# A change to a kernel

A Trainium2 kernel in raw Bass. Each change is traced through the code before it is run; then its result is given, and at the end why.

## The inputs

From the reference program:

~~~python
D_MODEL = 1024
BATCH = 1
SEQ = 256
DEPTH = 2
CHUNK = 64
POOL_WIDTH = D_MODEL // 4
POOL_WINDOWS = (2, 4, 8, 16)
POOL_GROUPS = len(POOL_WINDOWS)
POOL_GROUP_DIM = POOL_WIDTH // POOL_GROUPS
CONV_WIDTH = D_MODEL // 4
CONV_KERNEL = 31
ATTN_HEADS = 8
HEAD_DIM = 64
ATTN_WIDTH = ATTN_HEADS * HEAD_DIM
N_BRANCH = 3
Q_BLOCK = 128
D_FF = 2816
N_EXPERTS = 8
TOP_K = 2
D_FF_EXPERT = 3584
EPS = 1e-6
N_DENSE = (DEPTH + 1) // 2
N_MOE = DEPTH // 2
OFF_POOL = 0
OFF_CONV = OFF_POOL + POOL_WIDTH
OFF_Q = OFF_CONV + 2 * CONV_WIDTH
OFF_K = OFF_Q + ATTN_WIDTH
OFF_V = OFF_K + ATTN_WIDTH
OFF_F = OFF_V + ATTN_WIDTH
OFF_G = OFF_F + ATTN_HEADS
IN_COLS = OFF_G + N_BRANCH * D_MODEL
kernel_name = "hybrid_pool_conv_fox_moe_trunk"
_drawn_inputs = setup_inputs
def setup_inputs(seed: int = 0) -> dict:
    key = jax.random.key(seed)
    ks = jax.random.split(key, 32)
    L, D = DEPTH, D_MODEL
    nrm = lambda k, shape, fan_in: jax.random.normal(k, shape, jnp.float32) * (fan_in ** -0.5)
    gain = lambda k, shape: 1.0 + 0.05 * jax.random.normal(k, shape, jnp.float32)
    small = lambda k, shape: 0.02 * jax.random.normal(k, shape, jnp.float32)
    return {
        "x": jax.random.normal(ks[0], (BATCH, SEQ, D), jnp.float32),
        "g_mix": gain(ks[1], (L, D)),
        "w_in": nrm(ks[2], (L, D, IN_COLS), D),
        "b_gate": small(ks[3], (L, N_BRANCH * D)),
        "b_forget": jax.random.uniform(ks[4], (L, ATTN_HEADS), jnp.float32, 1.0, 6.0),
        "pool_w": nrm(ks[5], (L, POOL_GROUPS, POOL_GROUP_DIM, POOL_GROUP_DIM), POOL_GROUP_DIM),
        "pool_scale": gain(ks[6], (L, POOL_WIDTH)),
        "conv_w": nrm(ks[7], (L, CONV_KERNEL, CONV_WIDTH), CONV_KERNEL),
        "conv_b": small(ks[8], (L, CONV_WIDTH)),
        "conv_ln_g": gain(ks[9], (L, CONV_WIDTH)),
        "conv_ln_b": small(ks[10], (L, CONV_WIDTH)),
        "q_norm_g": gain(ks[11], (L, HEAD_DIM)),
        "k_norm_g": gain(ks[12], (L, HEAD_DIM)),
        "w_br_pool": nrm(ks[13], (L, POOL_WIDTH, D), POOL_WIDTH),
        "w_br_conv": nrm(ks[14], (L, CONV_WIDTH, D), CONV_WIDTH),
        "w_br_attn": nrm(ks[15], (L, ATTN_WIDTH, D), ATTN_WIDTH),
        "w_out": nrm(ks[16], (L, D, D), D),
        "g_ffn": gain(ks[17], (L, D)),
        "ffn_w1": nrm(ks[18], (N_DENSE, D, D_FF), D),
        "ffn_w3": nrm(ks[19], (N_DENSE, D, D_FF), D),
        "ffn_w2": nrm(ks[20], (N_DENSE, D_FF, D), D_FF),
        "router_w": nrm(ks[21], (N_MOE, D, N_EXPERTS), D),
        "exp_w1": nrm(ks[22], (N_MOE, N_EXPERTS, D, D_FF_EXPERT), D),
        "exp_w3": nrm(ks[23], (N_MOE, N_EXPERTS, D, D_FF_EXPERT), D),
        "exp_w2": nrm(ks[24], (N_MOE, N_EXPERTS, D_FF_EXPERT, D), D_FF_EXPERT),
    }
def setup_inputs(seed=0):
    import zlib
    import numpy as np
    out = dict(_drawn_inputs(seed))
    spreads = {}
    factors = {'b_gate': 2.678, 'conv_ln_b': 2.748, 'k_norm_g': 3.007}
    for name, (base, spread) in spreads.items():
        noise = np.random.default_rng([zlib.crc32(name.encode()), seed]).standard_normal(out[name].shape)
        drawn = base * np.exp(spread * noise) if base else spread * noise
        out[name] = __import__('jax').numpy.asarray(drawn.astype(out[name].dtype))
    for name, factor in factors.items():
        out[name] = (out[name] * factor).astype(out[name].dtype)
    return out
~~~

## The kernel

This version passes the check below. Parts that the changes do not touch are left out, as marked.

~~~python
from contextlib import ExitStack
import numpy as np
import concourse.bass as bass
from concourse import mybir
F32 = mybir.dt.float32
F32R = mybir.dt.float32r
I32 = mybir.dt.int32
U32 = mybir.dt.uint32
ALU = mybir.AluOpType
ACT = mybir.ActivationFunctionType
AX_X = mybir.AxisListType.X
P = 128
D = 1024
KC = D // P
S = 256
TT = S // P
# ... lines 17 to 27 left out
EXTRA_JOBS = 3
# ... lines 29 to 79 left out
def trunk(nc, xt, consts, params, w_in, w_br_pool, w_br_conv, w_br_attn, w_out,
          ffn_w1, ffn_w3, ffn_w2, exp_w1, exp_w3, exp_w2, out):
    with ExitStack() as ctx:
# ... lines 83 to 167 left out
        tmp8 = sb("tmp8", [P, TT, 8])
        cnt = sb("cnt", [P, 6, 8])
        over = sb("over", [P, EXTRA_JOBS, 8])
        jobs = sb("jobs", [P, 3, TT, 12])
# ... lines 172 to 232 left out
        def _(sp):
# ... lines 234 to 291 left out
            njobs = sp.value_load(jobi[0:1, 12:13], min_val=EXPERTS, max_val=EXPERTS + EXTRA_JOBS)
# ... lines 293 to 300 left out
        def _(pool):
            for l in range(DEPTH):
# ... lines 303 to 306 left out
                for m in range(4):
                    pool.wait_ge(s["unit_used_dve"], len(DVE_UNITS) * l + DVE_UNITS.index(25 + m) + 1)
                    dst = hf[:, 2 * m:2 * m + 2, :]
                    nc.gpsimd.tensor_tensor(dst, dst, gate[:, 8 + 2 * m:8 + 2 * m + 2, :],
                                            ALU.add).then_inc(s["two_merged"], 1)
# ... lines 312 to 318 left out
        def _(act):
# ... lines 320 to 508 left out
            def experts():
# ... lines 510 to 586 left out
                njobs = act.value_load(jobi[0:1, 12:13], min_val=EXPERTS, max_val=EXPERTS + EXTRA_JOBS)
# ... lines 588 to 612 left out
        def _(dve):
            steps = [0]
            def step(ins):
                ins.then_inc(s["dve_step"], 1)
                steps[0] += 1
            def stepped():
                dve.wait_ge(s["dve_step"], steps[0])
# ... lines 620 to 622 left out
            def norm(nn):
# ... lines 624 to 631 left out
                for k in range(KC):
                    if nn == 0 and k == 4:
                        small_low(0)
                    nc.vector.scalar_tensor_tensor(
                        out=hf[:, k, :], in0=xT[:, k, :], scalar=A(nn // 2, (A_GMIX, A_GFFN)[nn % 2] + k),
                        in1=rinv[:, 0:S], op0=ALU.mult, op1=ALU.mult).then_inc(s["norm_h"], 1)
# ... lines 638 to 640 left out
            def x_scaled_low(nn, m):
                dve.wait_ge(s["xg_high"], 4 * nn + m + 1)
                for k in (2 * m, 2 * m + 1):
                    ins = nc.vector.scalar_tensor_tensor(
                        out=yL[:, k, :], in0=xT[:, k, :], scalar=A(nn // 2, (A_GMIX, A_GFFN)[nn % 2] + k),
                        in1=yH[:, k, :].bitcast(F32), op0=ALU.mult, op1=ALU.subtract)
                ins.then_inc(s["xg_low"], 1)
            def mixer(l):
# ... lines 649 to 652 left out
                step(nc.vector.memset(zp[:, :, 0:PAD], 0.0))
# ... lines 654 to 657 left out
                def run_taps(n):
                    for c, k in taps[tapped[0]:tapped[0] + n]:
                        tapped[0] += 1
                        w = A(l, A_CONVW + c * TAPS + k)
                        if k == 0:
                            step(nc.vector.tensor_scalar(cv[:, c, :], zp[:, c, 0:S], w, A(l, A_CONVB + c), ALU.mult, ALU.add))
                            continue
                        dve.wait_ge(s["dve_step"], steps[0] - (k < TAPS - 1))
                        ins = nc.vector.scalar_tensor_tensor(out=cv[:, c, :], in0=zp[:, c, k:k + S], scalar=w,
                                                             in1=cv[:, c, :], op0=ALU.mult, op1=ALU.add)
                        if k < TAPS - 1:
                            step(ins)
                        else:
                            ins.then_inc(s["ln_taps"], 1)
                def head_max(h):
                    dve.wait_ge(s["scores"], 8 * l + h + 1)
                    for t, (a, z) in enumerate(((0, 128), (128, 384))):
                        nc.vector.tensor_reduce(negmax[:, h % 2, t:t + 1], bank[4 + h % 2][:, a:z], AX_X, ALU.max,
                                                negate=True).then_inc(s["max_done"], 1)
                def head_norm(h):
                    dve.wait_ge(s["exp_done"], 2 * (8 * l + h) + 2)
                    step(nc.vector.reciprocal(pinv[:, h % 2, :], psum_[:, h % 2, :]))
                    stepped()
                    for t, (a, z) in enumerate(((0, 128), (128, 384))):
                        nc.vector.tensor_scalar(prob[:, h % 2, a:z], prob[:, h % 2, a:z], pinv[:, h % 2, t:t + 1],
                                                None, ALU.mult).then_inc(s["prob_done"], 1)
                def branch(u):
# ... lines 685 to 689 left out
                    ins = nc.vector.scalar_tensor_tensor(out=to, in0=g, scalar=1.0, in1=fold(bank[UNIT_BANK[u]][:], 2),
                                                         op0=ALU.add, op1=ALU.mult)
                    ins.then_inc(s["unit_used_dve"], 1)
                    if br == 2:
                        dve.wait_ge(s["unit_used_dve"], len(DVE_UNITS) * l + DVE_UNITS.index(u) + 1)
                        dve.wait_ge(s["two_merged"], 4 * l + m + 1)
                        nc.vector.tensor_tensor(dst, dst, g, ALU.add).then_inc(s["merged"], 1)
                def residual(u):
                    m = u - 33
                    unit_ready(dve, l, u)
                    if m == 0:
                        step(nc.vector.tensor_tensor(xT[:, 1, :], xT[:, 1, :], bank[4][:, S:2 * S], ALU.add))
                        stepped()
                        nc.vector.tensor_tensor(xT[:, 0, :], xT[:, 0, :], bank[UNIT_BANK[u]][:, 0:S],
                                                ALU.add).then_inc(s["unit_used_dve"], 1)
                        return
                    nc.vector.tensor_tensor(xT[:, 2 * m:2 * m + 2, :], xT[:, 2 * m:2 * m + 2, :],
                                            fold(bank[UNIT_BANK[u]][:], 2), ALU.add).then_inc(s["unit_used_dve"], 1)
                def merged_low(m):
                    dve.wait_ge(s["merged_high"], 4 * l + m + 1)
                    nc.vector.scalar_tensor_tensor(
                        out=hL[:, 2 * m:2 * m + 2, :], in0=hf[:, 2 * m:2 * m + 2, :], scalar=0.5,
                        in1=hH[:, 2 * m:2 * m + 2, :].bitcast(F32), op0=ALU.mult,
# ... lines 713 to 717 left out
                for n in range(3, MIX_PIECES):
# ... lines 719 to 721 left out
                    if n == 14:
                        dve.wait_ge(s["pool_lin"], l + 1)
                        for c in range(2):
                            ins = nc.vector.tensor_scalar(yf[:, c, :], bank[3][:, c * S:c * S + S], A(l, A_PSCALE + c),
                                                          None, ALU.mult)
# ... lines 727 to 735 left out
                    if n == 20:
                        dve.wait_ge(s["ln_mean"], l + 1)
                        for c in range(CONVC):
                            nc.vector.scalar_tensor_tensor(out=cv[:, c, :], in0=bank[3][:, 0:S], scalar=-1.0 / 256,
                                                           in1=cv[:, c, :], op0=ALU.mult, op1=ALU.add).then_inc(s["ln_zc"], 1)
                    if n == 22:
                        dve.wait_ge(s["ln_root"], l + 1)
                        step(nc.vector.reciprocal(rinv[:, 0:S], rt[:, 0:S]))
                        stepped()
                        for c in range(CONVC):
                            step(nc.vector.scalar_tensor_tensor(out=cv[:, c, :], in0=cv[:, c, :], scalar=A(l, A_LNG + c),
                                                                in1=rinv[:, 0:S], op0=ALU.mult, op1=ALU.mult))
                        stepped()
                        for c in range(CONVC):
                            nc.vector.tensor_scalar(cv[:, c, :], cv[:, c, :], A(l, A_LNB + c), None,
                                                    ALU.add).then_inc(s["ln_v"], 1)
                    if n == 23:
                        y_low_attn(2)
                        dve.wait_ge(s["ln_th"], l + 1)
                        step(nc.vector.scalar_tensor_tensor(out=cs[:], in0=cs[:], scalar=1.0, in1=cv[:],
                                                            op0=ALU.add, op1=ALU.mult))
                        stepped()
                        nc.vector.tensor_scalar(yf[:], cs[:], 0.5, None, ALU.mult).then_inc(s["y_full"], 1)
# ... lines 759 to 779 left out
                    if n == 5:
                        dve.wait_ge(s["f_logits"], l + 1)
                        step(nc.vector.tensor_tensor(
                            fg[:, 0, :].rearrange("p (t h) -> p t h", t=TT), bank[3][:, 256:272].rearrange("p (t h) -> p t h", t=TT),
                            A(l, A_BF, 8).unsqueeze(1).to_broadcast([P, TT, HEADS]), ALU.add))
                        stepped()
                        nc.vector.scalar_tensor_tensor(out=fg[:, 1, :], in0=fg[:, 0, :], scalar=-1.0, in1=fg[:, 0, :],
                                                       op0=ALU.mult, op1=ALU.max).then_inc(s["f_soft"], 1)
                        nc.vector.tensor_scalar(fg[:, 4, :], fg[:, 0, :], 0.0, None, ALU.min).then_inc(s["f_soft"], 1)
                    split_low(dve, b + n)
                    if n == 6:
                        dve.wait_ge(s["unit_used_act"], len(ACT_UNITS) * l + ACT_UNITS.index(3) + 1)
                        step(nc.vector.tensor_scalar(cs[:], cs[:], 0.5, 0.5, ALU.mult, ALU.add))
                        stepped()
                        nc.vector.tensor_tensor(zp[:, :, PAD:], cs[:], fold(bank[UNIT_BANK[2]][:], 2),
                                                ALU.mult).then_inc(s["unit_used_dve"], 1)
                        dve.wait_ge(s["unit_used_dve"], len(DVE_UNITS) * l + 1)
                    if 8 <= n <= 11:
                        u = n - 4
                        dve.wait_ge(s["qk_root"], 4 * l + u - P_Q + 1)
                        step(nc.vector.reciprocal(rinv[:], rt[:]))
                        stepped()
                        nc.vector.scalar_tensor_tensor(
                            out=qk[:, 2 * (u - P_Q):2 * (u - P_Q) + 2, :], in0=fold(bank[UNIT_BANK[u]][:], 2),
                            scalar=A(l, A_QG if u < P_K else A_KG), in1=fold(rinv[:], 2),
                            op0=ALU.mult, op1=ALU.mult).then_inc(s["unit_used_dve"], 1)
                    if n == 9:
# ... lines 807 to 812 left out
                        nc.vector.tensor_tensor(sel8[:], ident[:, 0:8], ident[:, 32:40],
                                                ALU.add).then_inc(s["head_rows"], 1)
# ... lines 815 to 829 left out
            def dense():
                norm(1)
                def block_steps(par_, before, last=False, first=False):
                    if last:
                        dve.wait_ge(s["d_low"], before)
                    if first:
                        both = rinv[:, 0:S].unsqueeze(1).to_broadcast([P, 2, S])
                        dve.wait_ge(s["used"], DENSE0 + 2)
                        for m, b in enumerate((0, 2)):
                            at = slice(m * S, m * S + S)
                            nc.vector.tensor_tensor(sl[:, at], bank[b][:, at], rinv[:, 0:S], ALU.mult).then_inc(s["d_scaled"], 1)
                        split_low(dve, DENSE0 + 3)
                        dve.wait_ge(s["d_silu"], 1)
                        step(nc.vector.tensor_tensor(fold(gu[:], 2), fold(gu[:], 2), both, ALU.mult))
                        stepped()
                        step(nc.vector.tensor_tensor(gu[:, 0:S], gu[:, 0:S], bank[0][:, S:2 * S], ALU.mult))
                        stepped()
                        nc.vector.tensor_tensor(gu[:, S:2 * S], gu[:, S:2 * S], bank[2][:, 0:S], ALU.mult).then_inc(s["d_mult"], 1)
                    else:
                        dve.wait_ge(s["d_silu"], before + 1)
                        nc.vector.tensor_tensor(gu[:], sl[:], bank[2 + par_][:], ALU.mult).then_inc(s["d_mult"], 1)
# ... lines 851 to 856 left out
                        if not (first and u == 0):
                            split_low(dve, c, i)
                            split_low(dve, c + 1, i)
                        block_steps(u, i * 2 + u, first=first and u == 0)
                        split_low(dve, c + 2, i)
                pair(0, first=True)
                with dve.Fori(1, (DENSE_BLOCKS - 1) // 2) as i:
                    pair(i)
                split_low(dve, DENSE0 + DENSE_PIECES - 1)
                block_steps(0, DENSE_BLOCKS - 1, last=True)
                split_low(dve, BASE[1])
                for m in range(4):
                    if m < 3:
                        dve.wait_ge(s["d_y"], m + 1)
                    else:
                        dve.wait_ge(s["used"], BASE[1])
                    nc.vector.tensor_tensor(xT[:, 2 * m:2 * m + 2, :], xT[:, 2 * m:2 * m + 2, :], fold(bank[4 + m][:], 2),
                                            ALU.add).then_inc(s["d_res"], 1)
                    if m:
                        x_scaled_low(2, m - 1)
                x_scaled_low(2, 3)
                split_low(dve, BASE[1] + 1)
                split_low(dve, BASE[1] + 2)
                dve.wait_ge(s["d_res"], 4)
            def ht_low(f):
                t, half_ = GROUPS[f]
                cols = slice(512 * half_, 512 * half_ + 512)
                dve.wait_ge(s["ht_high"], f + 1)
                nc.vector.scalar_tensor_tensor(out=htL[:, t, cols], in0=bank[XG_BANKS[f]][:], scalar=rtok[:, t:t + 1],
                                               in1=htH[:, t, cols].bitcast(F32), op0=ALU.mult,
                                               op1=ALU.subtract).then_inc(s["ht_low"], 1)
            def route():
                iota8 = C(C_IOTA)[:, 0:8]
                step(nc.vector.memset(jobs[:], 0.0))
                step(nc.vector.memset(jobf[:], 0.0))
                dve.wait_ge(s["f_raw"], 3)
                nc.vector.tensor_copy(f8, bank[7][0:8, S:2 * S]).then_inc(s["f_copied"], 1)
                dve.wait_ge(s["norm_root"], 4)
                nc.vector.reciprocal(rtok, root2).then_inc(s["norm_step"], 1)
                dve.wait_ge(s["norm_step"], 4)
                dve.wait_ge(s["r_logits"], 1)
                for t in range(TT):
                    step(nc.vector.tensor_scalar(lg[:, t, :], bank[7][:, 8 * t:8 * t + 8], rtok[:, t:t + 1], None, ALU.mult))
                stepped()
                for t in range(TT):
                    step(nc.vector.max(top[:, t, :], lg[:, t, :]))
                stepped()
                for t in range(TT):
                    step(nc.vector.max_index(topi[:, t, :], top[:, t, :], lg[:, t, :]))
                nc.vector.tensor_tensor(wt[:, 0, :], top[:, :, 1], top[:, :, 0], ALU.subtract).then_inc(s["r_lg"], 1)
                stepped()
                step(nc.vector.tensor_copy(topf[:], topi[:]))
                stepped()
                for t in range(TT):
                    for a in range(2):
                        step(nc.vector.tensor_scalar(pick[:, a, t, :], iota8, topf[:, t, a:a + 1], None, ALU.is_equal))
                stepped()
                sel = jobs[:, 0, :, 0:8]
                nc.vector.tensor_tensor(sel, pick[:, 0], pick[:, 1], ALU.add).then_inc(s["r_pick"], 1)
                ht_low(0)
                ht_low(1)
                dve.wait_ge(s["r_rank"], 1)
                nc.vector.tensor_copy(jobs[:, 1, :, 0:8], bank[7][:, 32:48].rearrange("p (t e) -> p t e", t=TT)).then_inc(s["tables"], 1)
                step(nc.vector.tensor_copy(cnt[:, 0, :], bank[7][:, 64:72]))
                dve.wait_ge(s["tables"], 1)
                make_perm(0, perm, 0)
                ht_low(2)
                ht_low(3)
            def job_weights():
                dve.wait_ge(s["r_exp"], 1)
                step(nc.vector.tensor_scalar(wt[:, 2, :], wt[:, 1, :], 1.0, None, ALU.add))
                stepped()
                step(nc.vector.reciprocal(wt[:, 3, :], wt[:, 2, :]))
                stepped()
                step(nc.vector.tensor_tensor(wt[:, 2, :], wt[:, 1, :], wt[:, 3, :], ALU.mult))
                stepped()
                for t in range(TT):
                    step(nc.vector.tensor_scalar(tmp8[:, t, :], pick[:, 1, t, :], wt[:, 2, t:t + 1], None, ALU.mult))
                stepped()
                for t in range(TT):
# ... lines 937 to 944 stand in the diff
                step(nc.vector.tensor_tensor(cnt[:, 2, :], cnt[:, 1, :], cnt[:, 4, :], ALU.mult))
                stepped()
                step(nc.vector.max(cnt[:, 3, :], cnt[:, 2, :]))
                step(nc.vector.tensor_reduce(cnt[:, 5, 0:1], cnt[:, 1, :], AX_X, ALU.add))
                stepped()
                for k in range(EXTRA_JOBS):
# ... lines 951 to 963 stand in the diff
                step(nc.vector.tensor_scalar(jobf[:, 12:13], cnt[:, 5, 0:1], float(EXPERTS), None, ALU.add))
                stepped()
                step(nc.vector.tensor_scalar(jobf[:, 8:8 + EXTRA_JOBS], jobf[:, 8:8 + EXTRA_JOBS], float(EXPERTS - 1), None, ALU.min))
                stepped()
                nc.vector.tensor_copy(jobi[:], jobf[:]).then_inc(s["jobs_ready"], 1)
            def make_perm(q, dst, j):
                for t in range(TT):
                    nc.vector.tensor_scalar(dst[:, t, :], C(C_IOTA), jobs[:, 1, t, bass.ds(j, 1)], jobs[:, q, t, bass.ds(j, 1)],
                                            ALU.is_equal, ALU.mult).then_inc(s["m_perm"], 1)
            def add_rows(count, q):
                dve.wait_ge(s["m_comb"], count + q + 1)
                dst = xacc[:, q // 2, 512 * (q % 2):512 * (q % 2) + 512]
# ... lines 976 to 981 stand in the diff
                    nc.vector.tensor_tensor(guE[:, 512 * a:512 * a + 512], slE[:, 512 * a:512 * a + 512], bank[(1, 6)[a]][:],
                                            ALU.mult).then_inc(s["m_mult"], 1)
                def t_low(count, a):
                    dve.wait_ge(s["m_high"], count)
                    ge = slice(512 * a, 512 * a + 512)
                    nc.vector.tensor_tensor(geL[:, ge], bank[TURN_BANKS[a]][:], geH[:, ge].bitcast(F32),
                                            ALU.subtract).then_inc(s["m_low"], 1)
                def y_low(j):
                    for h in range(2):
                        dve.wait_ge(s["m_yhigh"], j * 2 + (h + 1))
                        nc.vector.scalar_tensor_tensor(
                            out=ysL[:, 512 * h:512 * h + 512], in0=bank[2 + h][:], scalar=gslot[:],
                            in1=ysH[:, 512 * h:512 * h + 512].bitcast(F32), op0=ALU.mult,
                            op1=ALU.subtract).then_inc(s["m_ylow"], 1)
                def job(j):
                    r0, c = j * EXP_BLOCKS, MOE0
                    for k in range(3 if isinstance(j, int) else 0, 4):
                        split_low(dve, c + k, r0)
                    if not isinstance(j, int):
                        y_low(j)
                    c += 4
                    split_low(dve, c, r0)
                    mult(r0 + 1, j * JOB_PIECES + (MOE0 + 4), 0)
                    if isinstance(j, int):
                        dve.wait_ge(s["x_copied"], 4)
                    add_rows(j * 4, 0)
                    split_low(dve, c + 1, r0)
                    for i in range(WIDE):
                        for k in range(0 if i else 2, 6):
                            split_low(dve, c + k, r0)
                            if i == 0 and k == 2:
                                add_rows(j * 4, 1)
                            elif i == 0 and k == 4:
                                add_rows(j * 4, 2)
                            elif i == 1 and k == 1:
                                add_rows(j * 4, 3)
                        for a in range(2 if i else 1):
                            t_low(r0 + (2 * i + a if i else 1), a)
                        for k in range(6, 10):
                            split_low(dve, c + k, r0)
                        for a in range(2):
                            mult(r0 + (2 * i + 2 + a), j * JOB_PIECES + (c + 8), a)
                        if i:
                            split_low(dve, c + 10, r0)
                        if isinstance(j, int) and i == 0:
                            job_weights()
                        if i == 1:
                            make_perm(0, perm, j + 1)
                            make_perm(0, permC, j)
                            nc.vector.tensor_copy(gcol[:].unsqueeze(2), jobs[:, 2, :, bass.ds(j, 1)]).then_inc(s["m_gate"], 1)
# ... lines 1032 to 1039 stand in the diff
                    for a in range(2):
                        t_low(r0 + 2 * WIDE + a, a)
                    split_low(dve, c + 2, r0)
                    split_low(dve, c + 3, r0)
                job(0)
                dve.wait_ge(s["jobs_ready"], 1)
                njobs = dve.value_load(jobi[0:1, 12:13], min_val=EXPERTS, max_val=EXPERTS + EXTRA_JOBS)
                with dve.Fori(1, njobs) as j:
                    job(j)
                y_low(njobs)
                for q in range(4):
                    add_rows(njobs * 4, q)
            nc.vector.memset(warm, 1.0).then_inc(s["ones_set"], 1)
            nc.vector.memset(ones[:], 1.0).then_inc(s["ones_set"], 1)
            nc.vector.memset(wh[5][:, 0:512].bitcast(F32), 0.0).then_inc(s["ones_set"], 1)
            dve.wait_ge(s["gains_in"], 16)
            for m in range(4):
                if m == 2:
                    dve.wait_ge(s["first_high"], 1)
                    nc.vector.tensor_tensor(wl[0][:, 0:PIECE // 2], raw[0][:, 0:PIECE // 2], wh[0][:, 0:PIECE // 2].bitcast(F32),
                                            ALU.subtract).then_inc(s["first_low"], 1)
                dve.wait_ge(x_in[m], 16)
                x_scaled_low(0, m)
            dve.wait_ge(s["high_done"], 1)
            nc.vector.tensor_tensor(wl[0][:, PIECE // 2:], raw[0][:, PIECE // 2:], wh[0][:, PIECE // 2:].bitcast(F32),
                                    ALU.subtract).then_inc(s["split_done"], 1)
            split_low(dve, 1)
            split_low(dve, 2)
            for l in range(DEPTH):
                if l:
                    small_low(l)
                mixer(l)
                dense() if l == 0 else experts()
        @block.tensor
        def _(pe):
            def keep_awake(count, b, lhs, rhs):
                for i in range(count):
                    pe.matmul(bank[b][:], lhs, rhs, start=True, stop=True)
            def norm_stats(nn, m):
                pe.wait_ge(s["squares"], 4 * nn + m + 1)
                for k in (2 * m, 2 * m + 1):
                    ins = pe.matmul(bank[3][:, 0:S], ones[:], hf[:, k, :], start=k == 0, stop=k == KC - 1)
                if m == 3:
                    ins.then_inc(s["norm_stats"], 1)
            def small_h(dst, at, nn):
                terms = []
                for k in range(KC):
                    if k % 2 == 0:
                        pe.wait_ge(s["h_low_done"], 4 * nn + k // 2 + 1)
                    terms = [(wfH[:, at + 8 * k:at + 8 * k + P], wfL[:, at + 8 * k:at + 8 * k + P], hH[:, k, :], hL[:, k, :])]
                    ins = products(pe, dst, terms, start=k == 0, stop=k == KC - 1)
                ins.then_inc(s["f_raw"], 1)
            def small_turn(b, at, count, name):
                pe.wait_ge(s["f_copied"], count)
                for t in range(TT):
                    ins = pe.transpose(bank[b][:, at + 8 * t:at + 8 * t + 8], f8[:, t * P:t * P + P], C(C_IDENT)[0:8, 0:8])
                ins.then_inc(s[name], 1)
            def bank_free(l, u):
                v = UNIT_BEFORE[u]
                if v is not None:
                    who, name = (ACT_UNITS, "unit_used_act") if v in ACT_UNITS else (DVE_UNITS, "unit_used_dve")
                    pe.wait_ge(s[name], len(who) * l + who.index(v) + 1)
            def channel_unit(l, u, H, L, act_h, act_l, columns, between=None):
                bank_free(l, u)
                K = H.shape[1]
                for m in range(2):
                    if m and between:
                        between()
                    c0 = columns + m * P
                    for k in range(K):
                        ins = products(pe, bank[UNIT_BANK[u]][:, m * S:m * S + S], [
                            (H[:, k, c0:c0 + P], L[:, k, c0:c0 + P], act_h[:, k, :], act_l[:, k, :])],
                            start=k == 0, stop=k == K - 1)
                ins.then_inc(s["used" if UNIT_LAST[u] else "unit_part"], 1)
            def logits(k):
                if k % 2 == 0:
                    pe.wait_ge(s["xg_low"], 12 + k // 2 + 1)
                at = 64 + 8 * k
                return products(pe, bank[7][:, S:2 * S], [
                    (wfH[:, at:at + P], wfL[:, at:at + P], yH[:, k, :], yL[:, k, :])], start=k == 0, stop=k == KC - 1)
# ... lines 1120 to 1139 left out
            def mixer(l):
# ... lines 1141 to 1201 left out
                def head_scores(h):
# ... lines 1203 to 1214 left out
                    pe.matmul(B[:, 0:384], sel8[:, h:h + 1].to_broadcast([P, P]), crow[:], start=True, stop=False)
# ... lines 1216 to 1357 left out
            def experts():
# ... lines 1359 to 1373 left out
                sel = [jobs[:, 0, t, 0:8] for t in range(TT)]
# ... lines 1375 to 1482 left out
                njobs = pe.value_load(jobi[0:1, 12:13], min_val=EXPERTS, max_val=EXPERTS + EXTRA_JOBS)
# ... lines 1484 to 1549 left out
~~~

## The check

Each version is built for the chip and then run in the instruction-level simulator with its race detector on. The run must end, and the outputs must be finite and agree with the reference within bounds. A version can fail by a data race, a semaphore race, a deadlock, NaN or inf, wrong values, a read of memory that it has not written, or a refusal by the build. The simulator fills memory that was never written with NaN and refuses most reads of bytes that still belong to an earlier tile.

## Change 1, to the kernel above

~~~diff
--- before.py
+++ after.py
@@ -937,8 +937,16 @@
                     step(nc.vector.scalar_tensor_tensor(out=jobs[:, 2, t, 0:8], in0=pick[:, 0, t, :], scalar=wt[:, 3, t:t + 1],
                                                         in1=tmp8[:, t, :], op0=ALU.mult, op1=ALU.add))
                 stepped()
-            def job_extras():
+            def extra_columns(q):
+                for k in range(EXTRA_JOBS):
+                    step(nc.vector.tensor_tensor(tmp8[:], jobs[:, q, :, 0:8],
+                                                 over[:, k, :].unsqueeze(1).to_broadcast([P, TT, 8]), ALU.mult))
+                    stepped()
+                    step(nc.vector.tensor_reduce(jobs[:, q, :, 8 + k:9 + k], tmp8[:], AX_X, ALU.add))
+                    stepped()
+            def job_counts():
                 iota8 = C(C_IOTA)[:, 0:8]
+                stepped()
                 step(nc.vector.tensor_scalar(cnt[:, 1, :], cnt[:, 0, :], P + 0.5, None, ALU.is_gt))
                 step(nc.vector.tensor_scalar(cnt[:, 4, :], iota8, -1.0, 16.0, ALU.mult, ALU.add))
                 stepped()
@@ -951,13 +959,8 @@
                     step(nc.vector.scalar_tensor_tensor(out=over[:, k, :], in0=cnt[:, 2, :], scalar=cnt[:, 3, k:k + 1],
                                                         in1=cnt[:, 1, :], op0=ALU.is_equal, op1=ALU.mult))
                 stepped()
-                for k in range(EXTRA_JOBS):
-                    for q in range(3):
-                        step(nc.vector.tensor_tensor(tmp8[:], jobs[:, q, :, 0:8],
-                                                     over[:, k, :].unsqueeze(1).to_broadcast([P, TT, 8]), ALU.mult))
-                        stepped()
-                        step(nc.vector.tensor_reduce(jobs[:, q, :, 8 + k:9 + k], tmp8[:], AX_X, ALU.add))
-                        stepped()
+                for q in range(2):
+                    extra_columns(q)
                 step(nc.vector.tensor_scalar(jobs[:, 1, :, 8:8 + EXTRA_JOBS], jobs[:, 1, :, 8:8 + EXTRA_JOBS], -float(P), None, ALU.add))
                 step(nc.vector.tensor_copy(jobf[:, 0:8], iota8))
                 step(nc.vector.tensor_scalar(jobf[:, 8:8 + EXTRA_JOBS], cnt[:, 3, 0:EXTRA_JOBS], -1.0, 16.0, ALU.mult, ALU.add))
@@ -976,6 +979,8 @@
                 nc.vector.tensor_tensor(dst, dst, bank[COMBINE_BANKS[q]][:], ALU.add).then_inc(s["m_add"], 1)
             def experts():
                 route()
+                job_counts()
+                stepped()
                 def mult(count, up_done, a):
                     dve.wait_ge(s["used"], up_done)
                     dve.wait_ge(s["m_silu"], count)
@@ -1032,8 +1037,7 @@
                         if i:
                             split_low(dve, c + 11, r0)
                         if isinstance(j, int) and i == 1:
-                            job_extras()
-                            stepped()
+                            extra_columns(2)
                         c += 12 if i else 10
                     split_low(dve, c, r0)
                     split_low(dve, c + 1, r0)
~~~

### Trace

1. Hunks in order.
 - Hunk 1: `extra_columns(q)` is split out. It touches `tmp8`, `jobs[:, q]`, `over` and `dve_step`. `job_extras` becomes `job_counts` with a `stepped()` at its head.
 - Hunk 2: the inner k/q double loop becomes `for q in range(2): extra_columns(q)`, covering table rows 0 and 1 only.
 - Hunk 3: `job_counts()` and `stepped()` run right after `route()`, ahead of `job(0)`. This moves the `cnt`, `over`, `jobf` and `jobi` writes and the `jobs_ready` increment.
 - Hunk 4: in job 0 at i == 1, `job_extras(); stepped()` is replaced by `extra_columns(2)`.

2. Is `cnt[:, 0, :]` landed before `job_counts` reads it? It is written in `route` by `step(nc.vector.tensor_copy(cnt[:, 0, :], bank[7][:, 64:72]))`. The Trainium skill says that VectorE's DRAIN does not make a same-engine read-after-write safe, so a wait is needed. The new head `stepped()` waits for `dve_step >= steps[0]`, and that count includes the copy. `make_perm` and `ht_low` add no steps after it. The wait covers the copy exactly.

3. Inside `job_counts`:
 - `cnt[:, 1]` and `cnt[:, 4]` are steps, then `stepped()`, then `cnt[:, 2] = cnt1*cnt4`, then `stepped()`.
 - `cnt[:, 3]` by `max` and `cnt[:, 5, 0:1]` by the reduce follow, then `stepped()`.
 - The three `over[:, k]` writes come next, then `stepped()`.
 Beside the constant `iota8`, the only table this chain takes in is `cnt[:, 0]`. No routing weight enters it, so running it before `job_weights` changes no value.

4. `extra_columns(0)` reads `jobs[:, 0, :, 0:8]`. Does anything order the write of `sel`? It carries `.then_inc(s["r_pick"], 1)` and is not a step, so no `stepped()` covers it. `route` later waits on `r_rank >= 1` before copying the ranks. The rank product on TensorE takes `sel = [jobs[:, 0, t, 0:8] ...]` as an operand, though its own wait on `r_pick` is in omitted lines. The unchanged `make_perm(0, perm, 0)` in `route` reads the same row 0 after that `r_rank` wait, and so does the new reader. The chain is pick, rank product, `r_rank`. The printed lines give no other path, and none that breaks.

5. `extra_columns(1)` reads `jobs[:, 1, :, 0:8]`, written by the copy with `.then_inc(s["tables"], 1)`. `dve.wait_ge(s["tables"], 1)` stands in `route` before `make_perm`, so the read is ordered explicitly.

6. Hand run of `extra_columns(0)`.
 - k=0: `tmp8 = jobs[:,0,:,0:8] * over[:,0]`, wait, reduce to `[P, TT, 1]` at column 8, wait.
 - k=1: `tmp8` is rewritten only after the earlier reduce was waited for; the result goes to column 9.
 - k=2: column 10.
 The q=1 call does the same. The old order was k outer and q inner, and each (k, q) result depends only on columns 0 to 7 and `over`, so the order is immaterial. The `-float(P)` shift of row 1 follows the last wait and is applied once.

7. Could the new early writes to columns 8 to 10 collide with a reader of `jobs`? TensorE's `sel` stops at column 7. The preceding `make_perm(0, perm, 0)` reads column 0 of rows 0 and 1, at element offsets 0 and 12 within each row. The writes land at 8..10 and 20..22, so the bytes are disjoint. The memset of `jobs` is a step whose completion was waited for several times in `route`. Column 11 stays zero from it, as before.

8. `tmp8` is also used by `job_weights`, which runs at i == 0 of job 0. `extra_columns` ends on a wait after its last reduce, so that reuse is clean. `job_weights` ends with `stepped()` after `jobs[:, 2, t, 0:8]`, and `extra_columns(2)` at i == 1 then reads finished gates. Row 2 is thus reduced after it is written, which is the dependency the split must keep. `over` is written once and still holds its masks at that point.

9. Who reads row 2's extra columns? The copy to `gcol` uses `jobs[:, 2, :, bass.ds(j, 1)]`. In job 0 it reads column 0, before `extra_columns(2)` in program order and away from columns 8..10. In the `Fori`, j=1..7 reads base columns, and j=8 is the first extra one. `extra_columns(2)` closes with its own `stepped()`, so dropping the trailing call loses nothing.

10. `make_perm(0, perm, j + 1)` with j=7 reads column 8 of rows 0 and 1, written long before. At the last possible job j=10 it reads column 11, which is inside 12 and zero. Its indices are unchanged.

11. `jobs_ready` now rises before job 0. Can an engine proceed too early? The printed value loads take `jobi[0:1, 12:13]`, and the increment sits on `nc.vector.tensor_copy(jobi[:], jobf[:])`, the only printed write of `jobi`. The `jobf` chain before it is: columns 0:8 and 8:11, column 12, `stepped()`, the `min`, `stepped()`. The published data is complete. The waits in the SP, ScalarE and TensorE streams are in omitted lines. What the signal no longer implies is that VectorE reached i == 1 of job 0, and in particular that row 2 is finished. The printed row 2 readers (`gcol`, the extra reduce) are all on VectorE, and weight pieces and banks go by their own counters (`used`, `m_silu`, `m_add`). No printed consumer leans on the late position.

12. Does `jobs_ready` reach 1 exactly once? `job_counts()` is called once, and `experts()` only for l == 1. The wait after `job(0)` is simply already met.

13. Could the earlier block stall? It waits only on `dve_step`, raised by VectorE's own preceding instructions. The other engines wait a little longer for job 0's `split_low` work, with no cycle since the block needs nothing from them. The step counter stays consistent: all calls are outside the `Fori` loops, and job(j) with a register j reaches neither `job_weights` nor `extra_columns`. Each wait names the full total from one engine, so no alternative increment can meet it.

14. Names and operands: `extra_columns`, `job_counts` and `iota8` are defined before use. The second `stepped()` after `job_counts()` repeats a satisfied wait. The operands are the same SBUF fp32 patterns as in the old loop, with no new buffer.

15. Weighing. No fault was followed to a failure. The riskiest new access is the early read of `jobs[:, 0:2, :, 0:8]` and `cnt[:, 0]`, closed by the `r_rank` and `tables` waits in `route` and by the new head `stepped()`. The residual risk is an omitted stream that relied on the late `jobs_ready`. The forecast is that the version will pass.

Verdict before the run: it passes the check (chance of passing: 91 in 100).

### Result

The version passed the check. It also gave the right result on a Trainium2 chip.

## Why change 1 passed

A near version failed with a data race:

~~~text
RaceCondition: Single-core race (core 0)
READ(cnt) without proper synchronization with prior op WRITE(cnt) which is DVE instruction #551, but this READ is only synchronized with DVE instructions through #550.
Prior Instruction I-2694 : DVE TensorCopy out=[dt.float32@cnt_set:[[48, 128], [1, 8]]] in=[dt.float32@bank7_set+64:[[512, 128], [1, 8]]]  update:S[dve_step]++1
[cut]
~~~

From that version to this one:

~~~diff
--- before.py
+++ after.py
@@ -947,4 +947,5 @@
             def job_counts():
                 iota8 = C(C_IOTA)[:, 0:8]
+                stepped()
                 step(nc.vector.tensor_scalar(cnt[:, 1, :], cnt[:, 0, :], P + 0.5, None, ALU.is_gt))
                 step(nc.vector.tensor_scalar(cnt[:, 4, :], iota8, -1.0, 16.0, ALU.mult, ALU.add))
~~~

The riskiest place is the first read of `cnt[:, 0, :]`. `route` writes it with `step(nc.vector.tensor_copy(cnt[:, 0, :], bank[7][:, 64:72]))`, and the first instruction of `job_counts`, which now runs straight after `route()`, reads it. The Trainium skill's VectorE page says that the DRAIN between two Vector instructions does not make a same-engine read-after-write safe. The race detector asks for a wait that covers the copy; the operations in between did not satisfy it in the near version.

The near version lacked the first `stepped()` of `job_counts`. Its message names the `cnt` copy, which increments `dve_step`, as DVE instruction #551, and says the read was synchronized only through #550. Likely #550 is the `jobs[:, 1, :, 0:8]` copy just before it, which `dve.wait_ge(s["tables"], 1)` covers. The `make_perm` and `ht_low` calls in between wait on nothing that includes #551. The added `stepped()` waits for `steps[0]`, which counts the copy.

In the original kernel the read came at i == 1 of job 0, after the `stepped()` calls in `job_weights` had already covered the copy.

The other moved reads hold as well. Rows 0 and 1 are behind the `tables` wait, and row 2 is reduced only after `job_weights` ends with `stepped()`.

The trace in hindsight. The forecast was right. Step 2 decided it: it names the `cnt` copy, the missing order on one engine, and the head `stepped()` that covers it, which is just what the near version's message shows. Steps 5 and 8 rightly close rows 1 and 2.

One remark in step 4 is false: that no `stepped()` covers the write of `sel` and that the printed lines give no other path. The message counts order on VectorE as "through #550", so a wait for a later VectorE compute instruction covers the earlier ones, and both the `tables` wait and the head `stepped()` cover `sel`. The step's conclusion that the read is ordered still holds.

The path that step 4 names rests on left-out TensorE lines for the link from `r_pick` to `r_rank`, and step 11 rests on left-out consumers of `jobs_ready`. The clean run with the race detector on settles both doubts for the simulator. The chip run gave the right result, which agrees but does not by itself prove the ordering.

To carry over. When a block of VectorE work is moved up to stand directly behind its producer, check that between them stands an explicit drain or a wait that counts the increment of the producer or of a later VectorE compute instruction, directly or through another engine that waited for it, as in the chain pick, rank product, `r_rank`. The waits it used to inherit from code in between are gone, and queue order does not replace them.
